# Attention scores: DRAM repacking of Q/K replaced by 32-row matmuls on rotated Q/K kept in SBUF, with PSUM banks redistributed

A Trainium2 kernel in Tile, reviewed for correctness before it was run.

## The reference

~~~python
import math
import jax, jax.numpy as jnp
from jax import lax
import numpy as np
D_MODEL = 1024
BATCH = 1
SEQ = 512
DEPTH = 2
MIX_WIDTH = D_MODEL
CONV_A_WIDTH = MIX_WIDTH // 4
DIFF_WIDTH = MIX_WIDTH // 2
CONF_WIDTH = MIX_WIDTH - CONV_A_WIDTH - DIFF_WIDTH
N_DIFF_HEADS = 4
DIFF_HEAD_DIM = DIFF_WIDTH // (2 * N_DIFF_HEADS)
DIFF_V_DIM = 2 * DIFF_HEAD_DIM
SHORT_CONV_K = 3
CONF_CONV_K = 31
ROPE_THETA = 10000.0
Q_BLOCK = 128
FFN_HIDDEN = -(-8 * D_MODEL // (3 * 256)) * 256
RMS_EPS = 1e-6
LN_EPS = 1e-5
IN_SPLITS = [CONV_A_WIDTH, CONV_A_WIDTH, CONV_A_WIDTH,
             DIFF_WIDTH, DIFF_WIDTH, DIFF_WIDTH,
             2 * CONF_WIDTH]
IN_WIDTH = sum(IN_SPLITS)
kernel_name = "hybrid_shortconv_diffattn_conformer"
def rmsnorm(x, g):
    xf = x.astype(jnp.float32)
    y = xf * lax.rsqrt(jnp.mean(xf * xf, axis=-1, keepdims=True) + RMS_EPS)
    return (y * g.astype(jnp.float32)).astype(x.dtype)
def layernorm(x, g, b):
    xf = x.astype(jnp.float32)
    mu = jnp.mean(xf, axis=-1, keepdims=True)
    xc = xf - mu
    y = xc * lax.rsqrt(jnp.mean(xc * xc, axis=-1, keepdims=True) + LN_EPS)
    return (y * g.astype(jnp.float32) + b.astype(jnp.float32)).astype(x.dtype)
def causal_depthwise_conv(x, w):
    k, c = w.shape
    return lax.conv_general_dilated(
        x, w.astype(x.dtype)[:, None, :], window_strides=(1,), padding=((k - 1, 0),),
        dimension_numbers=("NWC", "WIO", "NWC"), feature_group_count=c)
def rope_tables(positions):
    inv_freq = 1.0 / (ROPE_THETA ** (jnp.arange(0, DIFF_HEAD_DIM, 2, dtype=jnp.float32) / DIFF_HEAD_DIM))
    ang = positions.astype(jnp.float32)[..., None] * inv_freq
    return jnp.cos(ang)[:, :, None, None, :], jnp.sin(ang)[:, :, None, None, :]
def apply_rope(x, cos, sin):
    xf = x.astype(jnp.float32)
    x1, x2 = jnp.split(xf, 2, axis=-1)
    out = jnp.concatenate([x1 * cos - x2 * sin, x2 * cos + x1 * sin], axis=-1)
    return out.astype(x.dtype)
def diff_attention(q, k, v, lam):
    b, s, _, h, d = q.shape
    nb = s // Q_BLOCK
    qb = q.reshape(b, nb, Q_BLOCK, 2, h, d).transpose(1, 0, 2, 3, 4, 5)
    key_idx = jnp.arange(s)
    scale = d ** -0.5
    def block(args):
        i, qi = args
        sc = jnp.einsum("bqmhd,bkmhd->bmhqk", qi, k,
                        preferred_element_type=jnp.float32) * scale
        q_idx = i * Q_BLOCK + jnp.arange(Q_BLOCK)
        mask = key_idx[None, :] <= q_idx[:, None]
        p = jax.nn.softmax(jnp.where(mask, sc, -jnp.inf), axis=-1)
        a = p[:, 0] - lam * p[:, 1]
        return jnp.einsum("bhqk,bkhe->bqhe", a.astype(v.dtype), v)
    out = lax.map(block, (jnp.arange(nb), qb))
    return out.transpose(1, 0, 2, 3, 4).reshape(b, s, h, DIFF_V_DIM)
def mixing_layer(h, cos, sin, w_in, short_conv_w, glu_b, conf_dw_w, conf_dw_b,
                 conf_ln_g, conf_ln_b, lam_q1, lam_k1, lam_q2, lam_k2, diff_subln_g,
                 w_out, lam_init):
    b, s, _ = h.shape
    u = jnp.einsum("bsd,de->bse", h, w_in)
    offs = np.cumsum(IN_SPLITS)[:-1].tolist()
    a_b, a_c, a_x, q, k, v, c_in = jnp.split(u, offs, axis=-1)
    y_a = a_b * causal_depthwise_conv(a_c * a_x, short_conv_w)
    q = apply_rope(q.reshape(b, s, 2, N_DIFF_HEADS, DIFF_HEAD_DIM), cos, sin)
    k = apply_rope(k.reshape(b, s, 2, N_DIFF_HEADS, DIFF_HEAD_DIM), cos, sin)
    v = v.reshape(b, s, N_DIFF_HEADS, DIFF_V_DIM)
    lam = (jnp.exp(jnp.sum(lam_q1.astype(jnp.float32) * lam_k1.astype(jnp.float32)))
           - jnp.exp(jnp.sum(lam_q2.astype(jnp.float32) * lam_k2.astype(jnp.float32)))
           + lam_init)
    o = diff_attention(q, k, v, lam)
    o = rmsnorm(o, diff_subln_g) * (1.0 - lam_init)
    y_b = o.reshape(b, s, DIFF_WIDTH)
    c = c_in + glu_b
    c = c[..., :CONF_WIDTH] * jax.nn.sigmoid(c[..., CONF_WIDTH:])
    c = causal_depthwise_conv(c, conf_dw_w) + conf_dw_b
    y_c = jax.nn.silu(layernorm(c, conf_ln_g, conf_ln_b))
    y = jnp.concatenate([y_a, y_b, y_c], axis=-1)
    return jnp.einsum("bse,ed->bsd", y, w_out)
def swiglu(h, w_gate, w_up, w_down):
    g = jnp.einsum("bsd,df->bsf", h, w_gate)
    u = jnp.einsum("bsd,df->bsf", h, w_up)
    return jnp.einsum("bsf,fd->bsd", jax.nn.silu(g) * u, w_down)
def setup_inputs(seed: int = 0) -> dict:
    key = jax.random.key(seed)
    ks = iter(jax.random.split(key, 32))
    f32 = jnp.float32
    def nrm(shape, scale):
        return jax.random.normal(next(ks), shape, f32) * scale
    x = jax.random.normal(next(ks), (BATCH, SEQ, D_MODEL), f32)
    offsets = jax.random.randint(next(ks), (BATCH, 1), 0, 1024, dtype=jnp.int32)
    positions = offsets + jnp.arange(SEQ, dtype=jnp.int32)[None, :]
    return {
        "x": x,
        "positions": positions,
        "mix_norm_g": 1.0 + nrm((DEPTH, D_MODEL), 0.02),
        "w_in": nrm((DEPTH, D_MODEL, IN_WIDTH), D_MODEL ** -0.5),
        "short_conv_w": nrm((DEPTH, SHORT_CONV_K, CONV_A_WIDTH), SHORT_CONV_K ** -0.5),
        "glu_b": nrm((DEPTH, 2 * CONF_WIDTH), 0.02),
        "conf_dw_w": nrm((DEPTH, CONF_CONV_K, CONF_WIDTH), CONF_CONV_K ** -0.5),
        "conf_dw_b": nrm((DEPTH, CONF_WIDTH), 0.02),
        "conf_ln_g": 1.0 + nrm((DEPTH, CONF_WIDTH), 0.02),
        "conf_ln_b": nrm((DEPTH, CONF_WIDTH), 0.02),
        "lam_q1": nrm((DEPTH, DIFF_HEAD_DIM), 0.1),
        "lam_k1": nrm((DEPTH, DIFF_HEAD_DIM), 0.1),
        "lam_q2": nrm((DEPTH, DIFF_HEAD_DIM), 0.1),
        "lam_k2": nrm((DEPTH, DIFF_HEAD_DIM), 0.1),
        "diff_subln_g": 1.0 + nrm((DEPTH, DIFF_V_DIM), 0.02),
        "w_out": nrm((DEPTH, MIX_WIDTH, D_MODEL), MIX_WIDTH ** -0.5),
        "ffn_norm_g": 1.0 + nrm((DEPTH, D_MODEL), 0.02),
        "w_gate": nrm((DEPTH, D_MODEL, FFN_HIDDEN), D_MODEL ** -0.5),
        "w_up": nrm((DEPTH, D_MODEL, FFN_HIDDEN), D_MODEL ** -0.5),
        "w_down": nrm((DEPTH, FFN_HIDDEN, D_MODEL), FFN_HIDDEN ** -0.5),
        "final_norm_g": 1.0 + nrm((D_MODEL,), 0.02),
    }
def reference(x, positions, mix_norm_g, w_in, short_conv_w, glu_b, conf_dw_w, conf_dw_b,
              conf_ln_g, conf_ln_b, lam_q1, lam_k1, lam_q2, lam_k2, diff_subln_g, w_out,
              ffn_norm_g, w_gate, w_up, w_down, final_norm_g):
    cos, sin = rope_tables(positions)
    for l in range(DEPTH):
        lam_init = 0.8 - 0.6 * math.exp(-0.3 * l)
        h = rmsnorm(x, mix_norm_g[l])
        x = x + mixing_layer(h, cos, sin, w_in[l], short_conv_w[l], glu_b[l], conf_dw_w[l],
                             conf_dw_b[l], conf_ln_g[l], conf_ln_b[l], lam_q1[l], lam_k1[l],
                             lam_q2[l], lam_k2[l], diff_subln_g[l], w_out[l], lam_init)
        h = rmsnorm(x, ffn_norm_g[l])
        x = x + swiglu(h, w_gate[l], w_up[l], w_down[l])
    return rmsnorm(x, final_norm_g)
_drawn_inputs = setup_inputs
def setup_inputs(seed=0):
    import zlib
    import numpy as np
    out = dict(_drawn_inputs(seed))
    spreads = {}
    factors = {'glu_b': 5.753,
     'conf_dw_b': 3.065,
     'conf_ln_g': 6.194,
     'conf_ln_b': 6.331,
     'lam_k1': 2.804,
     'diff_subln_g': 4.198,
     'ffn_norm_g': 3.298,
     'final_norm_g': 2.954}
    for name, (base, spread) in spreads.items():
        noise = np.random.default_rng([zlib.crc32(name.encode()), seed]).standard_normal(out[name].shape)
        drawn = base * np.exp(spread * noise) if base else spread * noise
        out[name] = __import__('jax').numpy.asarray(drawn.astype(out[name].dtype))
    for name, factor in factors.items():
        out[name] = (out[name] * factor).astype(out[name].dtype)
    return out
~~~

## The kernel before

This version passed the check below.

~~~python
import math
from contextlib import ExitStack
import numpy as np
import concourse.bass as bass
import concourse.tile as tile
from concourse import mybir
from concourse._compat import with_exitstack
F32 = mybir.dt.float32
F32R = mybir.dt.float32r
I32 = mybir.dt.int32
AF = mybir.ActivationFunctionType
ALU = mybir.AluOpType
AX = mybir.AxisListType
PSUM = bass.MemoryType.PSUM
D = 1024
S = 512
L = 2
P = 128
KC = D // P
FF = 2816
FC = FF // P
FH = FC // 2
HD = 64
K3 = 3
K31 = 31
RMS_EPS = 1e-6
LN_EPS = 1e-5
QS = HD ** -0.5
NEG = -3.0e38
RQ = 0.375 * -0.5
UNITS = 96
POOL_TAPS = 8
KL = 4
FIN_POOL = [[0, 1, 2, 3, 4], [0, 1]]
C_MIXG, C_FFNG, C_SC, C_GLUB, C_DW, C_DWB, C_LNG, C_LNB, C_SUB = 0, 8, 16, 22, 26, 88, 90, 92, 94
C_LAYER = 95
C_FING = L * C_LAYER
C_INV = C_FING + 8
C_MISC = C_INV + 1
NCV = C_MISC + 1
YORDER = [6, 7, 2, 3, 0, 1, 4, 5]
YCUT = 6
MAGIC = 12582912.0
TWO_PI = 6.283185307179586
def _parts():
    def cut(v, bits):
        e = math.floor(math.log2(abs(v)))
        q = 2.0 ** (e - bits + 1)
        return math.floor(v / q) * q
    p1 = cut(TWO_PI, 12)
    p2 = cut(TWO_PI - p1, 12)
    p3 = float(np.float32(TWO_PI - p1 - p2))
    return p1, p2, p3
@with_exitstack
def trunk(ctx, tc, xT, pos, wu, cv, lamv, cst, out):
    nc = tc.nc
    V, A, G, T = nc.vector, nc.scalar, nc.gpsimd, nc.tensor
    def pool(name, bufs, **kw):
        return ctx.enter_context(tc.tile_pool(name=name, bufs=bufs, **kw))
    cp = pool("cp", 1)
    pw = pool("pw", 6)
    ph = pool("ph", 8)
    py = pool("py", 4)
    pv = pool("pv", 3)
    pk = pool("pk", 2)
    pt = pool("pt", 5)
    pr = pool("pr", 2)
    pc = pool("pc", 3)
    pe = pool("pe", 4)
    sm = pool("sm", 4)
    acc = pool("acc", 3, space=PSUM)
    sc = pool("sc", 2, space=PSUM)
    tp = pool("tp", 2, space=PSUM)
    av = pool("av", 1, space=PSUM)
    cvt = cp.tile([P, NCV], F32, name="cvt")
    x = [cp.tile([P, S], F32, name=f"x{k}") for k in range(KC)]
    wraw = {}
    wtiles = {}
    nwt = [0]
    AHEAD = 6 - 1
    def prep(i):
        if i >= 2 * L * UNITS or i in wtiles:
            return
        u, half = divmod(i, 2)
        if u not in wraw:
            wraw[u] = pw.tile([P, 2, 4 * P], F32, tag="raw", name=f"raw{u}", bufs=2)
            if u:
                nc.sync.dma_start(wraw[u].rearrange("p a b -> p (a b)"), wu[u])
            else:
                for j in range(2):
                    nc.sync.dma_start(wraw[u][:, j, :], wu[u, :, 4 * P * j:4 * P * j + 4 * P])
                    if j == 0:
                        nc.sync.dma_start(x[0], xT[0])
                        nc.sync.dma_start(cvt, cv)
        raw = wraw[u][:, half, :]
        t = pw.tile([P, 2, 4 * P], F32R, tag="w", name=f"w{i}")
        wtiles[i] = t
        A.copy(t[:, 0, :], raw)
        eng = G if (u % UNITS) < 30 and i % 3 else V
        eng.tensor_sub(t[:, 1, :], raw, t[:, 0, :].bitcast(F32))
    def next_half():
        i = nwt[0]
        nwt[0] += 1
        for j in range(AHEAD + 1):
            prep(i + j)
        return wtiles[i]
    class Blocks:
        def __init__(self):
            self.n = 4
        def __call__(self):
            if self.n == 4:
                self.t, self.n = next_half(), 0
            c = slice(self.n * P, self.n * P + P)
            self.n += 1
            return self.t[:, 0, c], self.t[:, 1, c]
    block = Blocks()
    def mm3(ps, rh, first, last, w=None):
        hi, lo = w or block()
        T.matmul(ps, lhsT=hi, rhs=rh[:, 0, :], start=first, stop=False)
        T.matmul(ps, lhsT=hi, rhs=rh[:, 1, :], start=False, stop=False)
        T.matmul(ps, lhsT=lo, rhs=rh[:, 0, :], start=False, stop=last)
    def side_by_side(n):
        for k in range(KC - n):
            w = next_half()
            for j in range(4):
                yield k, j, w
        ws = [next_half() for _ in range(n)]
        for j in range(4):
            for k in range(n):
                yield KC - n + k, j, ws[k]
    def four(name):
        return [acc.tile([P, S], F32, tag="acc", name=f"{name}{i}") for i in range(3)] + \
            [av.tile([P, S], F32, tag="av", name=f"{name}3")]
    def unit(h, name, pool=None):
        ps = (pool or acc).tile([P, S], F32, tag="sc" if pool else "acc", name=name)
        for k in range(KC):
            mm3(ps, h[k], k == 0, k == KC - 1)
        return ps
    warm = sm.tile([P, 1], F32, tag="nm", name="warm")
    V.memset(warm, 0.0)
    A.activation(warm, warm, AF.Square)
    wz = pt.tile([P, S], mybir.dt.bfloat16, tag="t", name="wz")
    V.memset(wz, 0.0)
    wp = tp.tile([P, S], F32, tag="tp", name="wp")
    for _ in range(10):
        T.matmul(wp, lhsT=wz[:, :P], rhs=wz, start=True, stop=True)
    prep(0)
    for k in range(1, KC):
        nc.sync.dma_start(x[k], xT[k])
        if k % 2 and k + 1 < AHEAD:
            prep(k)
            prep(k + 1)
    for i in range(1, AHEAD):
        prep(i)
    ones_d = cp.tile([P, P], F32, name="ones_d")
    nc.sync.dma_start(ones_d, cst[:, 1, :])
    ones_r = cp.tile([P, P], F32R, name="ones_r")
    G.tensor_copy(ones_r, ones_d)
    cs = pt.tile([P, 2, P], F32, tag="t", name="cs")
    nc.sync.dma_start(cs, cst[:, 0::2, :])
    idr = cp.tile([P, P], F32R, name="idr")
    maskr = cp.tile([P, P], F32R, name="maskr")
    G.tensor_copy(idr, cs[:, 0, :])
    G.tensor_copy(maskr, cs[:, 1, :])
    ident = idr.bitcast(F32)
    def misc(i):
        return cvt[:, C_MISC + i:C_MISC + i + 1]
    half_pi = misc(0)
    def make_h(k, gcol):
        g = cvt[:, gcol + k:gcol + k + 1]
        h = ph.tile([P, 2, S], F32R, tag="h", name=f"h{k}")
        A.activation(h[:, 0, :], x[k], AF.Copy, scale=g)
        V.scalar_tensor_tensor(h[:, 1, :], x[k], g, h[:, 0, :].bitcast(F32), ALU.mult, ALU.subtract)
        return h
    def add_square(k, run, eng):
        if k == 0:
            run = pt.tile([P, S], F32, tag="t", name="run")
            A.activation(run, x[0], AF.Square)
            return run
        sq = pt.tile([P, S], F32, tag="t", name="sq")
        A.activation(sq, x[k], AF.Square)
        (V if k == KC - 1 else eng).tensor_add(run, run, sq)
        return run
    def rsqrt(a, n, key):
        y = sm.tile([P, n], F32, tag=f"rq{key}", name=f"rq{key}", bufs=2)
        t = sm.tile([P, n], F32, tag=f"rt{key}", name=f"rt{key}", bufs=2)
        a2 = sm.tile([P, n], F32, tag=f"ra{key}", name=f"ra{key}", bufs=2)
        V.tensor_scalar(y.bitcast(I32), a.bitcast(I32), -0.5, 1597463007.0, ALU.mult, ALU.add)
        V.tensor_scalar(a2, a, 0.375 ** 2, None, ALU.mult)
        V.tensor_mul(t, a, y)
        V.tensor_mul(t, t, y)
        V.scalar_tensor_tensor(t, t, -10.0 / 3.0, t, ALU.add, ALU.mult)
        V.scalar_tensor_tensor(y, t, 5.0, y, ALU.add, ALU.mult)
        V.tensor_mul(t, a2, y)
        V.tensor_mul(t, t, y)
        V.scalar_tensor_tensor(y, t, -3.0, y, ALU.add, ALU.mult)
        return y
    def scale_of(parts, mul, eps, key, pool, ptag, n=4):
        ps = pool.tile([P, n], F32, tag=ptag, name="ssps")
        for b in range(n):
            for i, t in enumerate(parts):
                T.matmul(ps[:, b:b + 1], lhsT=t[:, b * P:b * P + P], rhs=ones_d[:, 0:1],
                         start=i == 0, stop=i == len(parts) - 1)
        a = sm.tile([P, n], F32, tag="sca" + key, name="sca", bufs=2)
        V.tensor_scalar(a, ps, mul, eps, ALU.mult, ALU.add)
        y = rsqrt(a, n, key)
        def diag(p, v, dt, tag, eng, **kw):
            dg = p.tile([P, n, P], dt, tag=tag, name="dg", **kw)
            for b in range(n):
                if eng is A:
                    A.activation(dg[:, b, :], ident, AF.Copy, scale=v[:, b:b + 1])
                else:
                    V.tensor_scalar(dg[:, b, :], ident, v[:, b:b + 1], None, ALU.mult)
            return dg.rearrange("p a b -> p (a b)")
        V.tensor_scalar(a, y, RQ * D, None, ALU.mult)
        if n < 4:
            dgs = [(diag(pe, a, F32, "at", V, bufs=3), ones_d)]
        else:
            ah = sm.tile([P, n], F32R, tag="ah" + key, name="ah", bufs=2)
            al = sm.tile([P, n], F32, tag="al" + key, name="al", bufs=2)
            V.tensor_copy(ah, a)
            V.tensor_sub(al, a, ah.bitcast(F32))
            dgs = [(diag(pt, ah.bitcast(F32), F32R, "t", V), ones_r), (diag(pt, al, F32R, "t", A), ones_r)]
        yield y
        pb = pool.tile([P, n * P], F32, tag=ptag, name="rbc")
        for i, (dg, o) in enumerate(dgs):
            T.matmul(pb, lhsT=o, rhs=dg, start=i == 0, stop=i == len(dgs) - 1)
        yield pb
    def make_r(run):
        y, pb = scale_of([run], 1.0, RMS_EPS, "r", tp, "tp")
        rT = sm.tile([P, 4], F32, tag="rT", name="rT", bufs=2)
        V.tensor_scalar(rT, y, RQ, None, ALU.mult)
        r = cp.tile([P, S], F32, tag="r", name="r")
        A.copy(r, pb)
        return r, rT
    def rope_tables():
        p1, p2, p3 = _parts()
        pi = pt.tile([P, P], I32, tag="t", name="posi")
        A.dma_start(pi, pos)
        w = pt.tile([P, 3, P], F32, tag="t", name="rt")
        ang, k, kl = (w[:, i, :] for i in range(3))
        kh = pt.tile([P, P], F32R, tag="t", name="kh")
        tab = pt.tile([P, 2, P], F32, tag="t", name="tab")
        cn, sn = tab[:, 0, :], tab[:, 1, :]
        V.tensor_copy(ang, pi)
        V.tensor_scalar(ang, ang, cvt[:, C_INV:C_INV + 1], None, ALU.mult)
        V.tensor_scalar(k, ang, 1.0 / TWO_PI, MAGIC, ALU.mult, ALU.add)
        V.tensor_scalar(k, k, -MAGIC, None, ALU.add)
        V.tensor_copy(kh, k)
        V.tensor_sub(kl, k, kh.bitcast(F32))
        for kk, p in ((kh.bitcast(F32), p1), (kl, p1), (kh.bitcast(F32), p2), (kl, p2), (k, p3)):
            V.scalar_tensor_tensor(ang, kk, -p, ang, ALU.mult, ALU.add)
        V.tensor_scalar(ang, ang, 3.1415925, -3.1415925, ALU.min, ALU.max)
        A.activation(sn, ang, AF.Sin)
        V.scalar_tensor_tensor(cn, ang, -1.0, ang, ALU.mult, ALU.min)
        A.activation(cn, cn, AF.Sin, bias=half_pi)
        dr = tc.dram_tile([32, 2, 4, P], F32, name="tab_dram")
        for b in range(4):
            A.dma_start(dr[:, :, b, :], tab[32 * b:32 * b + 32, :, :])
        return dr
    def pack_group(g, h, cosr, sinr):
        dq = tc.dram_tile([2, 2, 2, 32, 2, S], F32, name=f"dq{g}")
        dk = tc.dram_tile([2, 2, 2, 32, 2, S], F32, name=f"dk{g}")
        for isk, dr in ((False, dq), (True, dk)):
            ps = [unit(h, "qk", sc if g == 0 and not isk else None) for _ in range(2)]
            t = [pt.tile([P, S], F32, tag="t", name=f"ro{i}") for i in range(4)]
            V.tensor_mul(t[0], ps[0], cosr)
            V.tensor_mul(t[1], ps[0], sinr)
            V.tensor_mul(t[2], ps[1], sinr)
            V.tensor_mul(t[3], ps[1], cosr)
            V.tensor_sub(t[0], t[0], t[2])
            V.tensor_add(t[1], t[1], t[3])
            for ab in range(2):
                o = t[ab]
                hl = pr.tile([P, 2, S], F32R, tag="hl", name="hl")
                if isk:
                    A.copy(hl[:, 0, :], o)
                    V.tensor_sub(hl[:, 1, :], o, hl[:, 0, :].bitcast(F32))
                else:
                    A.mul(hl[:, 0, :], o, QS)
                    V.scalar_tensor_tensor(hl[:, 1, :], o, QS, hl[:, 0, :].bitcast(F32), ALU.mult, ALU.subtract)
                nc.sync.dma_start(dr[:, ab].rearrange("l h j m t -> (h j m) l t"), hl.bitcast(F32))
        packs = []
        for hh in range(2):
            q = pk.tile([P, 2, S], F32R, tag="q", name="pq")
            k1 = pk.tile([P, 2, S], F32R, tag="k1", name="pk1")
            k2 = pk.tile([64, 2, S], F32R, tag="k2", name="pk2")
            nc.sync.dma_start(q.rearrange("p m t -> p (m t)").bitcast(F32), dq[:, :, hh].rearrange("l a j m t -> (l a) j (m t)"))
            for half in range(2):
                nc.sync.dma_start(k1[64 * half:64 * half + 64].rearrange("p m t -> p (m t)").bitcast(F32), dk[0, :, hh].rearrange("a j m t -> a j (m t)"))
            nc.sync.dma_start(k2.rearrange("p m t -> p (m t)").bitcast(F32), dk[1, :, hh].rearrange("a j m t -> a j (m t)"))
            packs.append((q, k1, k2))
        return packs
    def values(h, rT):
        ws = four("v")
        for k, b, w in side_by_side(3):
            t = slice(b * P, b * P + P)
            T.matmul(ws[b], lhsT=h[k][:, 0, t], rhs=w[:, 0, :], start=k == 0, stop=False)
            T.matmul(ws[b], lhsT=h[k][:, 0, t], rhs=w[:, 1, :], start=False, stop=False)
            T.matmul(ws[b], lhsT=h[k][:, 1, t], rhs=w[:, 0, :], start=False, stop=k == KC - 1)
        vt = []
        for b in range(4):
            if b % 2 == 0:
                t = pv.tile([P, 2, S], F32, tag="v", name=f"vt{b}")
            A.activation(t[:, b % 2, :], ws[b], AF.Copy, scale=rT[:, b:b + 1])
            vt.append(t[:, b % 2, :])
        return vt
    class Head:
        def __init__(self, hh, packs, nlam, gsub):
            self.hh, self.packs, self.nlam, self.gsub = hh, packs, nlam, gsub
            self.lsum = sm.tile([P, 2, 4], F32, tag="lsum", name="lsum")
            self.ss = sm.tile([P, 4], F32, tag="ss", name="ss")
            self.e, self.at = {}, {}
            self.o = self.raw = None
        def weigh(self, qb):
            q, k1, k2 = self.packs
            lsum = self.lsum
            n = (qb + 1) * P
            qs = slice(qb * P, n)
            e = []
            for m in range(2):
                ps = sc.tile([P, S], F32, tag="sc", name="ps")
                T.matmul(ps[:, :n], lhsT=q[:, m, qs], rhs=k1[:, m, :n], start=True, stop=False)
                T.matmul(ps[:, :n], lhsT=q[:64, m, qs], rhs=k2[:, m, :n], start=False, stop=False)
                T.matmul(ps[:, qs], lhsT=idr, rhs=maskr, start=False, stop=True)
                nm = sm.tile([P, 1], F32, tag="nm", name="nm")
                V.tensor_reduce(nm, ps[:, :n], AX.X, ALU.max, negate=True)
                t = pe.tile([P, S], F32, tag="e", name="e")
                A.activation(t[:, :n], ps[:, :n], AF.Exp, bias=nm, accum_out=lsum[:, m, qb:qb + 1])
                e.append(t)
            c = sm.tile([P, 1], F32, tag="c", name="c")
            V.reciprocal(c, lsum[:, 1, qb:qb + 1])
            V.tensor_scalar(c, c, lsum[:, 0, qb:qb + 1], self.nlam, ALU.mult, ALU.mult)
            V.scalar_tensor_tensor(e[0][:, :n], e[1][:, :n], c, e[0][:, :n], ALU.mult, ALU.add)
            self.e[qb] = e[0]
        def turn(self, qb):
            n = (qb + 1) * P
            e = self.e.pop(qb)
            pT = tp.tile([P, S], F32, tag="tp", name="pT")
            for kb in range(qb + 1):
                ks = slice(kb * P, kb * P + P)
                T.transpose(pT[:, ks], e[:, ks], ident)
            at = pe.tile([P, S], F32, tag="at", name="at", bufs=3)
            A.copy(at[:, :n], pT[:, :n])
            self.at[qb] = at
        def values(self, qb, vt):
            if qb == 0:
                self.o = av.tile([P, 4, P], F32, tag="av", name="o")
                self.raw = pe.tile([P, 4, P], F32, tag="os", name="os", bufs=2)
            o = self.o[:, qb, :]
            at = self.at.pop(qb)
            es = slice(self.hh * P, self.hh * P + P)
            for kb in range(qb + 1):
                ks = slice(kb * P, kb * P + P)
                T.matmul(o, lhsT=at[:, ks], rhs=vt[kb][:, es], start=kb == 0, stop=kb == qb)
            junk = sm.tile([P, P], mybir.dt.bfloat16, tag="junk", name="junk", bufs=1)
            A.activation(junk, o, AF.Square, accum_out=self.ss[:, qb:qb + 1])
            A.copy(self.raw[:, qb, :], o)
        def finish(self):
            e1 = sm.tile([P, 4], F32, tag="e1", name="e1")
            l1 = self.lsum[:, 0, :]
            V.scalar_tensor_tensor(e1, l1, RMS_EPS, l1, ALU.mult, ALU.mult)
            V.scalar_tensor_tensor(e1, self.ss, 1.0 / P, e1, ALU.mult, ALU.add)
            y0 = rsqrt(e1, 4, "h")
            raw = self.raw
            for qb in range(4):
                V.tensor_scalar(raw[:, qb, :], raw[:, qb, :], y0[:, qb:qb + 1], RQ, ALU.mult, ALU.mult)
            pT = tp.tile([P, S], F32, tag="tp", name="oT")
            for qb in range(4):
                T.transpose(pT[:, qb * P:qb * P + P], raw[:, qb, :], ident)
            y = py.tile([P, 2, S], F32R, tag="yb", name="yb")
            A.activation(y[:, 0, :], pT, AF.Copy, scale=self.gsub)
            V.scalar_tensor_tensor(y[:, 1, :], pT, self.gsub, y[:, 0, :].bitcast(F32), ALU.mult, ALU.subtract)
            return y
    def conf_in(h, r, cb):
        pp = four("cc")
        for k, j, w in side_by_side(2):
            c = slice(j * P, j * P + P)
            mm3(pp[j], h[k], k == 0, k == KC - 1, (w[:, 0, c], w[:, 1, c]))
        pads = []
        for i in range(2):
            t = pt.tile([P, S], F32, tag="t", name="tc1")
            V.tensor_mul(t, pp[2 * i], r)
            t2 = pt.tile([P, S], F32, tag="t", name="tc2")
            V.tensor_mul(t2, pp[2 * i + 1], r)
            A.activation(t2, t2, AF.Sigmoid, bias=cvt[:, cb + C_GLUB + 2 + i:cb + C_GLUB + 3 + i])
            pad = pc.tile([P, S], F32, tag="pad", name="pad")
            V.scalar_tensor_tensor(pad, t, cvt[:, cb + C_GLUB + i:cb + C_GLUB + i + 1], t2, ALU.add, ALU.mult)
            pads.append(pad)
        return pads
    def conf_conv(pads, cb):
        ys = []
        for i in range(2):
            pad = pads[i]
            def wt(d):
                c = cb + C_DW + 31 * i + K31 - 1 - d
                return cvt[:, c:c + 1]
            acc = pc.tile([P, S], F32, tag="pad", name="acc")
            b = cvt[:, cb + C_DWB + i:cb + C_DWB + i + 1]
            V.tensor_scalar(acc, pad, wt(0), b, ALU.mult, ALU.add)
            for d in range(1 + POOL_TAPS, K31):
                V.scalar_tensor_tensor(acc[:, d:], pad[:, :S - d], wt(d), acc[:, d:], ALU.mult, ALU.add)
            for d in range(1, 1 + POOL_TAPS):
                t = pc.tile([P, S], F32, tag="a2" if d == 1 else "tap", name="tap", bufs=1 if d == 1 else 2)
                A.activation(t[:, d:], pad[:, :S - d], AF.Copy, scale=wt(d))
                if d == 1:
                    a2 = t
                else:
                    G.tensor_add(a2[:, d:], a2[:, d:], t[:, d:])
            G.tensor_add(acc[:, 1:], acc[:, 1:], a2[:, 1:])
            ys.append(acc)
        return ys
    def conf_out(accs, cb):
        s = pt.tile([P, S], F32, tag="t", name="lns")
        V.tensor_add(s, accs[0], accs[1])
        mu = acc.tile([P, S], F32, tag="acc", name="mu")
        T.matmul(mu, lhsT=ones_d, rhs=s, start=True, stop=True)
        sq = []
        for i in range(2):
            V.scalar_tensor_tensor(accs[i], mu, -4.0, accs[i], ALU.mult, ALU.add)
            t = pt.tile([P, S], F32, tag="t", name="lnsq")
            A.activation(t, accs[i], AF.Square)
            sq.append(t)
        V.tensor_add(sq[0], sq[0], sq[1])
        yield
        st = scale_of([sq[0]], 4.0, LN_EPS, "ln", acc, "acc")
        next(st)
        yield
        rs = pt.tile([P, S], F32, tag="t", name="lnr")
        A.copy(rs, next(st))
        ys = []
        for i in range(2):
            y = py.tile([P, 2, S], F32R, tag="ya", name="yc")
            ys.append(y)
            V.tensor_mul(accs[i], accs[i], rs)
            A.activation(accs[i], accs[i], AF.Silu, scale=cvt[:, cb + C_LNG + i:cb + C_LNG + i + 1],
                         bias=cvt[:, cb + C_LNB + i:cb + C_LNB + i + 1])
            A.copy(y[:, 0, :], accs[i])
            V.tensor_sub(y[:, 1, :], accs[i], y[:, 0, :].bitcast(F32))
        yield ys
    def short_conv(i, h, r, cb):
        def wt(d):
            c = cb + C_SC + 3 * i + K3 - 1 - d
            return cvt[:, c:c + 1]
        ps = unit(h, "ax")
        t = pt.tile([P, S], F32, tag="t", name="tx")
        V.tensor_mul(t, ps, r)
        G.tensor_mul(t, t, r)
        yield
        ps = unit(h, "ac")
        V.tensor_mul(t, ps, t)
        a = pt.tile([P, S], F32, tag="t", name="sacc")
        A.activation(a, t, AF.Copy, scale=wt(0))
        for d in range(1, K3):
            V.scalar_tensor_tensor(a[:, d:], t[:, :S - d], wt(d), a[:, d:], ALU.mult, ALU.add)
        G.tensor_mul(a, a, r)
        yield
        ps = unit(h, "ab")
        V.tensor_mul(a, ps, a)
        y = py.tile([P, 2, S], F32R, tag="ya", name="ya")
        A.copy(y[:, 0, :], a)
        V.tensor_sub(y[:, 1, :], a, y[:, 0, :].bitcast(F32))
        yield y
    def stream(ins, each):
        n = len(ins)
        for dc in range(KC):
            ps = acc.tile([P, S], F32, tag="acc", name="od")
            for k in range(n):
                mm3(ps, ins[k], k == 0, k == n - 1)
            each(dc, ps)
    def last_down(acts):
        NA = KC - 6
        H = S // 2
        run = pt.tile([P, S], F32, tag="t", name="run")
        for dc in range(KC):
            n = FH if dc < NA else FH - KL
            ps = acc.tile([P, S], F32, tag="acc", name="od")
            for k in range(n):
                mm3(ps, acts[k], k == 0, k == n - 1)
            V.tensor_add(x[dc], x[dc], ps)
            if dc == 0:
                A.activation(run, x[dc], AF.Square)
            elif dc < NA:
                sq = pt.tile([P, S], F32, tag="t", name="sq")
                A.activation(sq, x[dc], AF.Square)
                G.tensor_add(run, run, sq)
        last = [[block() for _ in range(KL)] for _ in range(6)]
        outs = [ph.tile([P, 2, S], F32, tag="h", name=f"fo{i}") for i in range(KC // 2)]
        g = [cvt[:, C_FING + k:C_FING + k + 1] for k in range(KC)]
        rb = []
        for i in range(2):
            cs = slice(i * H, i * H + H)
            for j in range(6):
                p, tag = ((acc, "acc"), (sc, "sc"))[j % 2]
                q = p.tile([P, H], F32, tag=tag, name="ol")
                for k in range(KL):
                    hi, lo = last[j][k]
                    rh = acts[FH - KL + k]
                    T.matmul(q, lhsT=hi, rhs=rh[:, 0, cs], start=k == 0, stop=False)
                    T.matmul(q, lhsT=hi, rhs=rh[:, 1, cs], start=False, stop=False)
                    T.matmul(q, lhsT=lo, rhs=rh[:, 0, cs], start=False, stop=k == KL - 1)
                t = x[NA + j][:, cs]
                V.tensor_add(t, t, q)
                sq = pe.tile([P, H], F32, tag="e", name="sqh")
                A.activation(sq, t, AF.Square)
                if j < 5:
                    V.tensor_add(run[:, cs], run[:, cs], sq)
            st = scale_of([run[:, cs], sq], 1.0, RMS_EPS, f"f{i}", tp, "tp", n=2)
            next(st)
            rb.append(next(st))
        for i in range(2):
            cs = slice(i * H, i * H + H)
            r = pt.tile([P, H], F32, tag="t", name="rf")
            A.copy(r, rb[i])
            for k in range(KC):
                o = outs[k // 2][:, k % 2, cs]
                A.activation(o, x[k][:, cs], AF.Copy, scale=g[k])
                if k in FIN_POOL[i]:
                    G.tensor_mul(o, o, r)
                else:
                    V.tensor_mul(o, o, rb[i])
                if k % 2:
                    nc.sync.dma_start(out[k - 1:k + 1, :, cs].rearrange("k p t -> p k t"), outs[k // 2][:, :, cs])
    def lambdas():
        lv = pt.tile([P, L, 4, HD], F32, tag="t", name="lv")
        A.dma_start(lv, lamv.partition_broadcast(P))
        lp = pt.tile([P, L, 2, HD], F32, tag="t", name="lp")
        V.tensor_mul(lp, lv[:, :, 0:2, :], lv[:, :, 2:4, :])
        la = sm.tile([P, L, 2], F32, tag="la", name="la", bufs=1)
        V.tensor_reduce(la, lp, AX.X, ALU.add)
        A.activation(la, la, AF.Exp)
        nlams, gsubs = [], []
        for l in range(L):
            lam_init = 0.8 - 0.6 * math.exp(-0.3 * l)
            nlam = sm.tile([P, 1], F32, tag=f"nlam{l}", name="nlam", bufs=1)
            V.tensor_sub(nlam, la[:, l, 0:1], la[:, l, 1:2])
            V.tensor_scalar(nlam, nlam, lam_init, -1.0, ALU.add, ALU.mult)
            gsub = sm.tile([P, 1], F32, tag=f"gsub{l}", name="gsub", bufs=1)
            c = l * C_LAYER + C_SUB
            V.tensor_scalar(gsub, cvt[:, c:c + 1], 1.0 - lam_init, None, ALU.mult)
            nlams.append(nlam)
            gsubs.append(gsub)
        return nlams, gsubs
    run = None
    h = []
    for k in range(KC):
        h.append(make_h(k, C_MIXG))
        run = add_square(k, run, V)
    tab = rope_tables()
    for l in range(L):
        cb = l * C_LAYER
        r, rT = make_r(run)
        pads = conf_in(h, r, cb)
        if l == 0:
            nlams, gsubs = lambdas()
        nlam, gsub = nlams[l], gsubs[l]
        ex = sm.tile([P, 1], F32, tag="nm", name="ex")
        A.activation(ex, pads[1][:, 0:1], AF.Exp, scale=0.0)
        cosr = pt.tile([P, S], F32, tag="cosr", name="cosr", bufs=1)
        sinr = pt.tile([P, S], F32, tag="sinr", name="sinr", bufs=1)
        for i, t in enumerate((cosr, sinr)):
            for q in range(2):
                A.dma_start(t[64 * q:64 * q + 64, :],
                            tab[:, i].rearrange("j b t -> j (b t)").unsqueeze(1).to_broadcast([32, 2, S]))
            V.tensor_mul(t, t, r)
        pk0 = pack_group(0, h, cosr, sinr)
        y = [None] * 8
        heads = [Head(i, pk0[i], nlam, gsub) for i in range(2)]
        its = [(i, qb) for i in range(4) for qb in range(4)]
        lag = 3
        vt = values(h, rT)
        for n in range(len(its) + lag + 2):
            if n == 3:
                pk1 = pack_group(1, h, cosr, sinr)
                heads += [Head(2 + i, pk1[i], nlam, gsub) for i in range(2)]
            if n == 7:
                accs = conf_conv(pads, cb)
            if 0 <= n - lag < len(its):
                i, qb = its[n - lag]
                heads[i].values(qb, vt)
            if 0 <= n - lag - 1 < len(its) and its[n - lag - 1][1] == 3:
                i = its[n - lag - 1][0]
                y[2 + i] = heads[i].finish()
            if 0 <= n - 1 < len(its):
                i, qb = its[n - 1]
                heads[i].turn(qb)
            if n < len(its):
                i, qb = its[n]
                heads[i].weigh(qb)
        sc0, sc1 = short_conv(0, h, r, cb), short_conv(1, h, r, cb)
        ln = conf_out(accs, cb)
        next(sc0), next(sc0)
        y[0] = next(sc0)
        next(ln)
        next(sc1)
        next(ln)
        next(sc1)
        y[6], y[7] = next(ln)
        y[1] = next(sc1)
        st = {"run": None, "h": []}
        def add_only(dc, ps):
            V.tensor_add(x[dc], x[dc], ps)
        def after_mix(dc, ps):
            V.tensor_add(x[dc], x[dc], ps)
            st["h"].append(make_h(dc, cb + C_FFNG))
            st["run"] = add_square(dc, st["run"], G)
        stream([y[i] for i in YORDER[:YCUT]], add_only)
        stream([y[i] for i in YORDER[YCUT:]], after_mix)
        h = st["h"]
        r = None
        run2 = st["run"]
        st = {"run": None, "h": []}
        def half_two(dc, ps):
            V.tensor_add(x[dc], x[dc], ps)
            if l + 1 < L:
                st["h"].append(make_h(dc, cb + C_LAYER + C_MIXG))
            st["run"] = add_square(dc, st["run"], G)
        for half in range(2):
            acts = []
            for f in range(FH):
                if r is None:
                    r, _ = make_r(run2)
                gp, up = unit(h, "gp"), unit(h, "up", sc)
                t = pt.tile([P, S], F32, tag="t", name="tg")
                V.tensor_mul(t, gp, r)
                A.activation(t, t, AF.Silu)
                G.tensor_mul(t, t, r)
                a = (py if f < 8 else pv).tile([P, 2, S], F32R, tag=("yb", "ya", "v")[f // 4], name="act")
                V.tensor_mul(t, up, t)
                A.copy(a[:, 0, :], t)
                V.tensor_sub(a[:, 1, :], t, a[:, 0, :].bitcast(F32))
                acts.append(a)
            if half and l == L - 1:
                last_down(acts)
            else:
                stream(acts, half_two if half else add_only)
        h = st["h"]
        run = st["run"]
def _units(w_in, w_out, w_gate, w_up, w_down):
    res = []
    for l in range(L):
        wi = w_in[l].reshape(KC, P, -1)
        u = []
        def cols(idx):
            u.append(wi[:, :, idx].transpose(1, 0, 2).reshape(P, KC * P))
        def rng(o):
            return np.arange(o, o + P)
        def qk(base, g, ab):
            hh, j, m = np.meshgrid(np.arange(2), np.arange(32), np.arange(2), indexing="ij")
            return (base + m * 256 + (2 * g + hh) * 64 + ab * 32 + j).ravel()
        def pair(base, g):
            for ab in range(2):
                cols(qk(base, g, ab))
        cidx = np.concatenate([rng(2304), rng(2560), rng(2304 + P), rng(2560 + P)])
        for i in range(4):
            u.append(wi[2 * i:2 * i + 2][:, :, cidx].transpose(1, 0, 2).reshape(P, 2 * S))
        pair(768, 0)
        pair(1280, 0)
        for i in range(4):
            u.append(wi[2 * i:2 * i + 2, :, 1792:2304].transpose(1, 0, 2).reshape(P, 2 * S))
        pair(768, 1)
        pair(1280, 1)
        for i in range(2):
            cols(rng(512 + P * i))
            cols(rng(256 + P * i))
            cols(rng(P * i))
        def blocks(w, ks):
            b = w.reshape(-1, P, KC, P)[ks]
            b = b.transpose(2, 0, 1, 3).reshape(-1, 8, P, P)
            u.extend(b.transpose(0, 2, 1, 3).reshape(-1, P, 8 * P))
        blocks(w_out[l], YORDER[:YCUT])
        blocks(w_out[l], YORDER[YCUT:])
        wg = w_gate[l].reshape(KC, P, FF)
        wp = w_up[l].reshape(KC, P, FF)
        for half in range(2):
            for f in range(half * FH, half * FH + FH):
                for w in (wg, wp):
                    u.append(w[:, :, f * P:f * P + P].transpose(1, 0, 2).reshape(P, KC * P))
            ks = list(range(half * FH, half * FH + FH))
            if half and l == L - 1:
                b = w_down[l].reshape(FC, P, KC, P)[ks].transpose(2, 0, 1, 3)
                b = np.concatenate([v.reshape(-1, P, P) for v in (b[:KC - 6], b[KC - 6:, :FH - KL], b[KC - 6:, FH - KL:])])
                u.extend(b.reshape(-1, 8, P, P).transpose(0, 2, 1, 3).reshape(-1, P, 8 * P))
            else:
                blocks(w_down[l], ks)
        res.extend(u)
    assert len(res) == L * UNITS
    return np.ascontiguousarray(np.stack(res))
def kernel(x, positions, mix_norm_g, w_in, short_conv_w, glu_b, conf_dw_w, conf_dw_b,
           conf_ln_g, conf_ln_b, lam_q1, lam_k1, lam_q2, lam_k2, diff_subln_g, w_out,
           ffn_norm_g, w_gate, w_up, w_down, final_norm_g):
    import concourse.bacc as bacc
    from concourse.bass_utils import run_bass_kernel_spmd
    f = np.float32
    def a(v):
        return np.asarray(v)
    def col(v):
        return a(v).reshape(-1, P).T
    cvs = []
    for l in range(L):
        cvs += [col(mix_norm_g[l]), col(ffn_norm_g[l])]
        cvs += [a(short_conv_w[l])[:, i * P:i * P + P].T for i in range(2)]
        cvs += [col(glu_b[l])]
        cvs += [a(conf_dw_w[l])[:, i * P:i * P + P].T for i in range(2)]
        cvs += [col(conf_dw_b[l]), col(conf_ln_g[l]), col(conf_ln_b[l]), col(diff_subln_g[l])]
    cvs += [col(final_norm_g)]
    inv = f(1.0) / (10000.0 ** (np.arange(0, HD, 2) / HD)).astype(f)
    cvs += [np.tile(inv, 4).reshape(P, 1)]
    cvs += [np.full((P, 1), v, f) for v in (math.pi / 2,)]
    cvs = np.ascontiguousarray(np.concatenate(cvs, axis=1))
    assert cvs.shape == (P, NCV), cvs.shape
    tri = np.where(np.arange(P)[None, :] <= np.arange(P)[:, None], 0.0, NEG)
    cst = np.stack([np.eye(P), np.full((P, P), 1.0 / D), tri], axis=1).astype(f)
    arrays = {
        "xT": np.ascontiguousarray(a(x).reshape(S, D).T.reshape(KC, P, S)),
        "pos": np.ascontiguousarray(np.repeat(a(positions).reshape(4, 1, P), 32, axis=1).reshape(P, P)),
        "wu": _units(a(w_in), a(w_out), a(w_gate), a(w_up), a(w_down)),
        "cv": cvs,
        "lamv": np.ascontiguousarray(np.stack([a(lam_q1), a(lam_q2), a(lam_k1), a(lam_k2)], axis=1)),
        "cst": cst,
    }
    nc = bacc.Bacc("TRN2", target_bir_lowering=False, num_devices=1)
    args = [nc.dram_tensor(n, v.shape, mybir.dt.from_np(v.dtype), kind="ExternalInput").ap()
            for n, v in arrays.items()]
    args.append(nc.dram_tensor("yT", (KC, P, S), F32, kind="ExternalOutput").ap())
    with tile.TileContext(nc, schedule_with_timeline_sim=True) as tc:
        trunk(tc, *args)
    r = run_bass_kernel_spmd(nc, [arrays], core_ids=[0])
    return np.ascontiguousarray(np.asarray(r.results[0]["yT"]).reshape(D, S).T).reshape(1, S, D)
~~~

## The change

The rotated Q and K halves used to go out to DRAM and back, so that each head's hi/lo parts could be stacked over the contraction rows. The change keeps them in SBUF. It reorders the projection columns so that each (head, map) pair owns one contiguous 32-partition strip, and it builds each score from six 32-row matmuls (two rotary halves times three hi/lo products). The two maps alternate on different row strips and different PSUM banks so that they can overlap. PSUM is redistributed to give `sc` four banks, which also hold the four-way projections.

~~~diff
--- before.py
+++ after.py
@@ -61,17 +61,16 @@
     pw = pool("pw", 6)
     ph = pool("ph", 8)
     py = pool("py", 4)
     pv = pool("pv", 3)
-    pk = pool("pk", 2)
+    pk = pool("pk", 4)
     pt = pool("pt", 5)
-    pr = pool("pr", 2)
     pc = pool("pc", 3)
     pe = pool("pe", 4)
     sm = pool("sm", 4)
-    acc = pool("acc", 3, space=PSUM)
-    sc = pool("sc", 2, space=PSUM)
-    tp = pool("tp", 2, space=PSUM)
+    acc = pool("acc", 2, space=PSUM)
+    sc = pool("sc", 4, space=PSUM)
+    tp = pool("tp", 1, space=PSUM)
     av = pool("av", 1, space=PSUM)
     cvt = cp.tile([P, NCV], F32, name="cvt")
     x = [cp.tile([P, S], F32, name=f"x{k}") for k in range(KC)]
     wraw = {}
@@ -128,10 +127,9 @@
         for j in range(4):
             for k in range(n):
                 yield KC - n + k, j, ws[k]
     def four(name):
-        return [acc.tile([P, S], F32, tag="acc", name=f"{name}{i}") for i in range(3)] + \
-            [av.tile([P, S], F32, tag="av", name=f"{name}3")]
+        return [sc.tile([P, S], F32, tag="sc", name=f"{name}{i}") for i in range(4)]
     def unit(h, name, pool=None):
         ps = (pool or acc).tile([P, S], F32, tag="sc" if pool else "acc", name=name)
         for k in range(KC):
             mm3(ps, h[k], k == 0, k == KC - 1)
@@ -257,13 +255,12 @@
         dr = tc.dram_tile([32, 2, 4, P], F32, name="tab_dram")
         for b in range(4):
             A.dma_start(dr[:, :, b, :], tab[32 * b:32 * b + 32, :, :])
         return dr
-    def pack_group(g, h, cosr, sinr):
-        dq = tc.dram_tile([2, 2, 2, 32, 2, S], F32, name=f"dq{g}")
-        dk = tc.dram_tile([2, 2, 2, 32, 2, S], F32, name=f"dk{g}")
-        for isk, dr in ((False, dq), (True, dk)):
-            ps = [unit(h, "qk", sc if g == 0 and not isk else None) for _ in range(2)]
+    def rotated(g, h, cosr, sinr):
+        res = []
+        for isk in (False, True):
+            ps = [unit(h, "qk") for _ in range(2)]
             t = [pt.tile([P, S], F32, tag="t", name=f"ro{i}") for i in range(4)]
             V.tensor_mul(t[0], ps[0], cosr)
             V.tensor_mul(t[1], ps[0], sinr)
             V.tensor_mul(t[2], ps[1], sinr)
@@ -271,27 +268,17 @@
             V.tensor_sub(t[0], t[0], t[2])
             V.tensor_add(t[1], t[1], t[3])
             for ab in range(2):
                 o = t[ab]
-                hl = pr.tile([P, 2, S], F32R, tag="hl", name="hl")
+                hl = pk.tile([P, 2, S], F32R, tag=f"qk{int(isk)}", name="hl")
                 if isk:
                     A.copy(hl[:, 0, :], o)
                     V.tensor_sub(hl[:, 1, :], o, hl[:, 0, :].bitcast(F32))
                 else:
                     A.mul(hl[:, 0, :], o, QS)
                     V.scalar_tensor_tensor(hl[:, 1, :], o, QS, hl[:, 0, :].bitcast(F32), ALU.mult, ALU.subtract)
-                nc.sync.dma_start(dr[:, ab].rearrange("l h j m t -> (h j m) l t"), hl.bitcast(F32))
-        packs = []
-        for hh in range(2):
-            q = pk.tile([P, 2, S], F32R, tag="q", name="pq")
-            k1 = pk.tile([P, 2, S], F32R, tag="k1", name="pk1")
-            k2 = pk.tile([64, 2, S], F32R, tag="k2", name="pk2")
-            nc.sync.dma_start(q.rearrange("p m t -> p (m t)").bitcast(F32), dq[:, :, hh].rearrange("l a j m t -> (l a) j (m t)"))
-            for half in range(2):
-                nc.sync.dma_start(k1[64 * half:64 * half + 64].rearrange("p m t -> p (m t)").bitcast(F32), dk[0, :, hh].rearrange("a j m t -> a j (m t)"))
-            nc.sync.dma_start(k2.rearrange("p m t -> p (m t)").bitcast(F32), dk[1, :, hh].rearrange("a j m t -> a j (m t)"))
-            packs.append((q, k1, k2))
-        return packs
+                res.append(hl)
+        return res
     def values(h, rT):
         ws = four("v")
         for k, b, w in side_by_side(3):
             t = slice(b * P, b * P + P)
@@ -312,18 +299,23 @@
             self.ss = sm.tile([P, 4], F32, tag="ss", name="ss")
             self.e, self.at = {}, {}
             self.o = self.raw = None
         def weigh(self, qb):
-            q, k1, k2 = self.packs
+            qa, qb_, ka, kb = self.packs
             lsum = self.lsum
             n = (qb + 1) * P
             qs = slice(qb * P, n)
             e = []
+            pss = [sc.tile([P, S], F32, tag="sc", name="ps") for _ in range(2)]
+            for i, (q, k, ql, kl) in enumerate([(q, k, ql, kl) for q, k in ((qa, ka), (qb_, kb))
+                                               for ql, kl in ((0, 0), (0, 1), (1, 0))]):
+                for m in range(2):
+                    rows = slice(32 * (2 * (self.hh % 2) + m), 32 * (2 * (self.hh % 2) + m) + 32)
+                    T.matmul(pss[m][:, :n], lhsT=q[rows, ql, qs], rhs=k[rows, kl, :n], start=i == 0, stop=False)
             for m in range(2):
-                ps = sc.tile([P, S], F32, tag="sc", name="ps")
-                T.matmul(ps[:, :n], lhsT=q[:, m, qs], rhs=k1[:, m, :n], start=True, stop=False)
-                T.matmul(ps[:, :n], lhsT=q[:64, m, qs], rhs=k2[:, m, :n], start=False, stop=False)
-                T.matmul(ps[:, qs], lhsT=idr, rhs=maskr, start=False, stop=True)
+                T.matmul(pss[m][:, qs], lhsT=idr, rhs=maskr, start=False, stop=True)
+            for m in range(2):
+                ps = pss[m]
                 nm = sm.tile([P, 1], F32, tag="nm", name="nm")
                 V.tensor_reduce(nm, ps[:, :n], AX.X, ALU.max, negate=True)
                 t = pe.tile([P, S], F32, tag="e", name="e")
                 A.activation(t[:, :n], ps[:, :n], AF.Exp, bias=nm, accum_out=lsum[:, m, qb:qb + 1])
@@ -558,22 +550,21 @@
         A.activation(ex, pads[1][:, 0:1], AF.Exp, scale=0.0)
         cosr = pt.tile([P, S], F32, tag="cosr", name="cosr", bufs=1)
         sinr = pt.tile([P, S], F32, tag="sinr", name="sinr", bufs=1)
         for i, t in enumerate((cosr, sinr)):
-            for q in range(2):
-                A.dma_start(t[64 * q:64 * q + 64, :],
-                            tab[:, i].rearrange("j b t -> j (b t)").unsqueeze(1).to_broadcast([32, 2, S]))
+            for q in range(4):
+                A.dma_start(t[32 * q:32 * q + 32, :], tab[:, i].rearrange("j b t -> j (b t)"))
             V.tensor_mul(t, t, r)
-        pk0 = pack_group(0, h, cosr, sinr)
+        pk0 = rotated(0, h, cosr, sinr)
         y = [None] * 8
-        heads = [Head(i, pk0[i], nlam, gsub) for i in range(2)]
+        heads = [Head(i, pk0, nlam, gsub) for i in range(2)]
         its = [(i, qb) for i in range(4) for qb in range(4)]
         lag = 3
         vt = values(h, rT)
         for n in range(len(its) + lag + 2):
             if n == 3:
-                pk1 = pack_group(1, h, cosr, sinr)
-                heads += [Head(2 + i, pk1[i], nlam, gsub) for i in range(2)]
+                pk1 = rotated(1, h, cosr, sinr)
+                heads += [Head(2 + i, pk1, nlam, gsub) for i in range(2)]
             if n == 7:
                 accs = conf_conv(pads, cb)
             if 0 <= n - lag < len(its):
                 i, qb = its[n - lag]
@@ -645,9 +636,9 @@
             u.append(wi[:, :, idx].transpose(1, 0, 2).reshape(P, KC * P))
         def rng(o):
             return np.arange(o, o + P)
         def qk(base, g, ab):
-            hh, j, m = np.meshgrid(np.arange(2), np.arange(32), np.arange(2), indexing="ij")
+            hh, m, j = np.meshgrid(np.arange(2), np.arange(2), np.arange(32), indexing="ij")
             return (base + m * 256 + (2 * g + hh) * 64 + ab * 32 + j).ravel()
         def pair(base, g):
             for ab in range(2):
                 cols(qk(base, g, ab))
~~~

## The check

The check is the build for the chip, then a run in the instruction-level simulator with its race detector on. The run must end, and the outputs must be finite and agree with the reference within bounds. The ways it can end:

A. it passes
B. a data race: two accesses to the same memory (SBUF, PSUM or DRAM) that nothing orders, a PSUM bank conflict among them
C. a semaphore race: a wait that different increments can meet, or an increment or clear that is not ordered with a wait and can change what the wait sees
D. deadlock or hang: instructions wait on each other for ever, whether the build finds the cycle, the simulator stops, or the run times out
E. NaN or inf turns up in an output or on the way
F. wrong values: finite, but they differ from the reference by more than the check allows
G. a read of memory that was never written or still holds another tile's data, or an access out of bounds
H. the build refuses the kernel: no space, an operand or instruction that the hardware rules do not allow, or a check of the builder such as low-precision accumulation
I. the chip stops the program with an error

## The review, before the run

**Layout.** `qk` now meshes `hh, m, j`, so the column on partition 64·hh + 32·m + j is `base + m*256 + (2g+hh)*64 + ab*32 + j`. This matches the reference reshape `(2, N_DIFF_HEADS, DIFF_HEAD_DIM)`. `weigh` reads rows `32 * (2 * (self.hh % 2) + m)`. Heads 2 and 3 come from group 1, so `hh % 2` is correct for them.

The cos/sin tiles need frequency j = p mod 32. Four copies of `tab[:, i]` at `32*q` give that, and the four DMAs cover all 128 partitions before `V.tensor_mul(t, t, r)`.

**Score arithmetic.** `rotated` returns `[qa, qb, ka, kb]`, and `weigh` unpacks them in that order. The six products are hi·hi, hi·lo and lo·hi for each rotary half. The old packing computed the same sum, and `QS` is still applied once, to Q. The argument `qb` is not overwritten, because the tile is named `qb_`.

**PSUM accumulation.** `pss[0]` and `pss[1]` are each a full 2 KiB bank. Each gets `start` only at `i == 0`, over `:n`. The mask matmul then adds onto columns `qs`, which are already written. Two groups are open at once but in separate banks, so neither start flag clears the other's bits. The Trainium skill's PSUM page warns about different row tiles in one bank at the same time; here the two strips never share a bank. The full-height mask matmul follows a shorter one in the same bank, as it did before with `q[:64]`.

**Bank count.** acc 2 + sc 4 + tp 1 + av 1 = 8.
- `four` takes all four `sc` slots. `conf_in` and `values` drain theirs before the next user needs them.
- `rotated` holds two `acc` tiles at a time, and two exist.
- `conf_out` and `short_conv` interleave on two `acc` slots. Each tile's readers depend on no later `acc` tile.

**`tp` with one slot.** `make_r` is safe: `ssps` is freed by the `V.tensor_scalar(a, ps, ...)` read before `rbc` is written. `turn` and `finish` use their tiles one after another.

The tight case is `last_down`, where `rb[0]` stays in the only slot while the second `scale_of` wants `ssps`. The release of `rb[0]` needs `A.copy(r, rb[0])` and the three `V.tensor_mul(o, o, rb[0])` for k = 5, 6, 7. Those need only first-half `x`, the free `ph` slots for `outs`, and the next `t` slot. The second `scale_of` with `n=2` takes its diagonal from `pe`, not `t`. The dependency graph therefore has no cycle: the scheduler must hoist the first half's output work ahead of the second half's scale work. That costs overlap but does not block.

**SBUF.** `pk` is 4 slots × 2 tags × 4 KiB = 32 KiB per partition. The old `pk` (24 KiB) plus `pr` (8 KiB) was the same. Each layer writes four `qk0` and four `qk1` tiles. Layer 1 reuses slots whose readers in layer 0 are finished. No other use of `pr` remains.

**Weight stream.** The order of projection units on TensorE is unchanged (q pair, k pair, values, q pair, k pair), so `next_half` still matches `_units`.

**Uninitialised reads and races.** Every partition of each `hl` is written, both hi and lo, before the matmuls. The removed DRAM tiles take away hazards. F32R operands are now produced directly by F32R writes.

**Least trusted place.** It is `lhsT=q[rows, ql, qs]` at row starts 32, 64 and especially 96, in F32R, with no explicit tile position. The skill's TensorE page allows row positions 0/32/64/96 taken from the operands' start partitions, and both operands use the same `rows`. A builder that will not infer 96 would refuse the kernel. The old code used only row start 0 in this function, so it gives no evidence on that point.

A 63%, B 3%, C 1%, D 8%, E 1%, F 4%, G 1%, H 18%, I 1%

Forecast: A

## The result

The version passed the check. It also gave the right result on a Trainium2 chip.

## Which parts matter

Each of these was run through the same check:

- the change without its part at lines 65 to 67 (from `pk = pool("pk", 2)`) of the kernel before: passed the check

## Why

The run decides the outcome: the version passed, and the chip also gave the right result. The reasons below come from reading the code, except where a run is named.

**Row strips.** `rows` starts at `32 * (2 * (self.hh % 2) + m)`, which gives 0 and 32 for heads 0 and 2, and 64 and 96 for heads 1 and 3. The mesh `hh, m, j` puts frequency j of map m on partition 64·hh + 32·m + j, so each strip holds one head and one map. `lhsT` and `rhs` take the same `rows`. The build accepted all four starts.

Keeping the old mesh `hh, j, m` would have mixed the two maps in every strip. Keeping the old doubled cos/sin broadcast would have rotated by the wrong frequencies. Both slips give finite wrong values. Not run.

**Two open accumulations.** The loop alternates `m`, but `pss[0]` and `pss[1]` are separate full-bank tiles. Each has one `start=i == 0` over `:n`. The mask matmul then adds onto `qs`, which lies inside `:n` and is already written. Within one bank the six products all use the same strip. The mask matmul uses all 128 rows, so it is not a second disjoint row tile.

Putting both maps in one bank would let the second `start` clear the first map's written-bits, and would aim two row tiles at one bank. Not run.

**Arithmetic.** The pairs `((0, 0), (0, 1), (1, 0))` over both rotary halves give hi·hi, hi·lo and lo·hi. These are the same products that the stacked `q`, `k1` and `k2` gave before.

**PSUM slots.** The pools take 2 + 4 + 1 + 1 = 8 banks. `four` fills `sc`. Its readers, the `V.tensor_mul` by `r` in `conf_in` and the `A.activation` in `values`, need no later `sc` tile.

The one `tp` slot is tightest in `last_down`. There `rb[0]` is held while the second `scale_of` wants `ssps`, and the readers of `rb[0]` come later in the code. They are `A.copy(r, rb[i])` and the multiplies for k = 5, 6, 7. They need first-half columns of `x`, the `outs` slots and one `t` slot. None of these waits for the second half, because with `n=2` the diagonal comes from `pe`. So there is no cycle, and the build found none. A second-half diagonal taken from tag `t`, which the code writes before the copy `r`, or a first-half output that needed the second half, would have closed one. Not run.

**Q and K slots.** Four slots per tag let group 1 be written while heads 0 and 1 still read group 0. The run without the pool lines kept `pk` at 2 bufs and passed, so the four slots are not needed to pass it.

With two slots, group 1's `hl` tiles wait for `weigh` calls of heads 0 and 1 at n = 3 to 7, which follow `rotated(1, ...)` in the code. Those calls use `sc`, `pe` and `sm`, and neither `t` nor the weight tiles; the `turn` and `values` calls of the heads, which free their `e` and `at` tiles, use neither as well. So they can go ahead. The undone part also brings `pr` back, with nothing allocated from it.

**Not settled.** No run isolates the `tp`, `acc` and `sc` counts, the strip matmuls or the column order. No timing is shown, so any gain from overlapping strips, or loss from the single `tp` slot, is unknown.

## On a chip

The Trainium skill's PSUM page says that two TensorE writes from different row tiles into one bank and quadrant at once raise an error, or at small widths silently give wrong sums; nothing shown says whether the simulator models this. The code keeps the two strips in separate banks, and the reported chip run gave the right result. Speed on the chip is not shown.

## The review in hindsight

The forecast was right. Two steps decided it. The first was working through `last_down` with one `tp` slot: the review listed what the readers of `rb[0]` need and found that "The dependency graph therefore has no cycle". The second was checking that the two open accumulations sit "in separate banks".

The place named as least trusted, row starts up to 96 in F32R, was a fair open question. The code before used only row start 0 in `weigh`, and nothing printed before the run showed that the builder takes the other starts. The build accepted them, which closes the largest rival letter, H at 18%.

One gap remains. On `pk`, the review checked the space and the reuse in layer 1, but did not ask whether four slots per tag are required within a layer. Listing what the later `weigh` calls need, as was done for `rb[0]`, would have pointed to two being enough, and the run with those lines undone passed. This did not affect the forecast.

## What to carry to other kernels

When a layout moves from DRAM repacking into partition strips, check the column order, every per-partition table and the row slices as one mapping. For matmuls on different row strips that may overlap, check that no start flag falls in a PSUM bank and quadrant where another accumulation is open, and that matmuls from two different strips do not write one bank and quadrant at the same time, even within one accumulation. When a pool shrinks, list what each held tile's later readers need, and look for a path back to the tile that waits. A larger buffer count may serve overlap only: here the same change with two slots per tag also passed.
